# A change to a kernel

A Trainium2 kernel in raw Bass. Each change is traced through the code before it is run; then its result is given, and at the end why.

## The inputs

From the reference program:

~~~python
D_MODEL = 1024
BATCH = 1
SEQ = 512
DEPTH = 2
GRID_W = 64
CTX_LEN = 256
ROPE_THETA = 10000.0
EPS = 1e-6
NEG_INF = -1e30
Q_BLOCK = 128
D_FF = 4 * D_MODEL
MLA_HEADS = 8
MLA_NOPE = 64
MLA_ROPE = 32
MLA_V = 64
MLA_Q_RANK = 256
MLA_KV_RANK = 128
MLA_SCALE = (MLA_NOPE + MLA_ROPE) ** -0.5
DIFF_HEADS = 4
DIFF_HD = 64
DIFF_SCALE = DIFF_HD ** -0.5
GQA_HEADS = 8
GQA_KV_HEADS = 2
GQA_GROUP = GQA_HEADS // GQA_KV_HEADS
GQA_HD = 64
NA_HEADS = 8
NA_HD = 64
NA_WIN_ROWS = 8
NA_WIN_COLS = 16
NA_COL_CHUNK = 16
NA_COL_BAND = NA_COL_CHUNK + NA_WIN_COLS
HEAD_SCALE = GQA_HD ** -0.5
EVEN_SPLITS = (MLA_Q_RANK, MLA_KV_RANK, MLA_ROPE,
               DIFF_HEADS * 2 * DIFF_HD, DIFF_HEADS * 2 * DIFF_HD, DIFF_HEADS * 2 * DIFF_HD)
EVEN_IN = sum(EVEN_SPLITS)
EVEN_MIX = MLA_HEADS * MLA_V + DIFF_HEADS * 2 * DIFF_HD
ODD_IN = sum(ODD_SPLITS)
ODD_MIX = GQA_HEADS * GQA_HD + NA_HEADS * NA_HD
kernel_name = 'hybrid_flow_backbone'
_drawn_inputs = setup_inputs
def setup_inputs(seed: int = 0) -> dict:
    key = jax.random.key(seed)
    ks = jax.random.split(key, 22)
    n_even, n_odd = (DEPTH + 1) // 2, DEPTH // 2
    f32 = jnp.float32
    nrm = lambda k, shape: jax.random.normal(k, shape, f32)
    lin = lambda k, shape, fan_in: nrm(k, shape) * fan_in ** -0.5
    gain = lambda k, shape: 1.0 + 0.02 * nrm(k, shape)
    return {
        'x': nrm(ks[0], (BATCH, SEQ, D_MODEL)),
        'c': nrm(ks[1], (BATCH, D_MODEL)),
        'ctx': nrm(ks[2], (BATCH, CTX_LEN, D_MODEL)),
        'c_ctx': nrm(ks[3], (D_MODEL,)),
        'w_ada': lin(ks[4], (DEPTH, D_MODEL, 6 * D_MODEL), D_MODEL),
        'b_ada': 0.01 * nrm(ks[5], (DEPTH, 6 * D_MODEL)),
        'norm_g': gain(ks[6], (DEPTH, 4, D_MODEL)),
        'w_ff1': lin(ks[7], (DEPTH, D_MODEL, D_FF), D_MODEL),
        'w_ff2': lin(ks[8], (DEPTH, D_FF, D_MODEL), D_FF),
        'w_in_even': lin(ks[9], (n_even, D_MODEL, EVEN_IN), D_MODEL),
        'w_out_even': lin(ks[10], (n_even, EVEN_MIX, D_MODEL), EVEN_MIX),
        'mla_q_norm': gain(ks[11], (n_even, MLA_Q_RANK)),
        'mla_w_uq': lin(ks[12], (n_even, MLA_Q_RANK, MLA_HEADS * (MLA_NOPE + MLA_ROPE)), MLA_Q_RANK),
        'mla_kv_norm': gain(ks[13], (n_even, MLA_KV_RANK)),
        'mla_w_ukv': lin(ks[14], (n_even, MLA_KV_RANK, MLA_HEADS * (MLA_NOPE + MLA_V)), MLA_KV_RANK),
        'diff_lambda': 0.1 * nrm(ks[15], (n_even, 4, DIFF_HD)),
        'diff_subln': gain(ks[16], (n_even, 2 * DIFF_HD)),
        'w_in_odd': lin(ks[17], (n_odd, D_MODEL, ODD_IN), D_MODEL),
        'w_out_odd': lin(ks[18], (n_odd, ODD_MIX, D_MODEL), ODD_MIX),
        'gqa_qk_norm': gain(ks[19], (n_odd, 2, GQA_HD)),
        'na_rpb': 0.1 * nrm(ks[20], (n_odd, NA_HEADS, 2 * NA_WIN_ROWS - 1, 2 * NA_WIN_COLS - 1)),
    }
def setup_inputs(seed=0):
    import zlib
    import numpy as np
    out = dict(_drawn_inputs(seed))
    spreads = {}
    factors = {'b_ada': 2.724,
     'mla_q_norm': 8.0,
     'mla_kv_norm': 8.0,
     'diff_subln': 18.868,
     'gqa_qk_norm': 8.0,
     'na_rpb': 8.0}
    for name, (base, spread) in spreads.items():
        noise = np.random.default_rng([zlib.crc32(name.encode()), seed]).standard_normal(out[name].shape)
        drawn = base * np.exp(spread * noise) if base else spread * noise
        out[name] = __import__('jax').numpy.asarray(drawn.astype(out[name].dtype))
    for name, factor in factors.items():
        out[name] = (out[name] * factor).astype(out[name].dtype)
    return out
~~~

## The kernel

This version passes the check below. Parts that the changes do not touch are left out, as marked.

~~~python
from contextlib import ExitStack
import numpy as np
import concourse.bass as bass
from concourse import mybir
F32 = mybir.dt.float32
F32R = mybir.dt.float32r
BF16 = mybir.dt.bfloat16
I32 = mybir.dt.int32
ALU = mybir.AluOpType
ACT = mybir.ActivationFunctionType
AX = mybir.AxisListType
P = 128
D = 1024
KT = D // P
SEQ, CTX = 512, 256
TOK = SEQ + CTX
NT, NTL = TOK // P, SEQ // P
# ... lines 18 to 20 left out
UW = 256
UE = KT * UW
MLA_H, NOPE, ROPE, QH = 8, 64, 32, 96
MLA_SCALE = float(QH) ** -0.5
HEAD_SCALE = 0.125
LAM_INIT = 0.8 - 0.6
CHUNKS, CC, BAND = 4, 16, 32
BAND_START = [min(max(CC * j - 8, 0), GRID_W - BAND) for j in range(CHUNKS)]
EVEN_STARTS = [0, 256, 416, 672, 928, 1184, 1440, 1696]
# ... lines 30 to 35 stand in the diff
def attention_steps():
    return ([("mla", h, t) for h in range(MLA_H) for t in range(NT)]
            + [("diff", h, t) for h in range(4) for t in range(NT)])
def odd_rounds():
# ... lines 40 to 58 stand in the diff
    N_GQA, N_ODD = 32, len(rounds)
    N_GROUPS = N_GQA // 2 + N_ODD - N_GQA
    jobs = side_jobs()
# ... lines 62 to 73 stand in the diff
    loads_ff1 = len(loads)
    loads += [("ff", None)] * 32
    with ExitStack() as stack:
        sem = lambda name: stack.enter_context(nc.semaphore(name))
        at = [1152]
        def place(name, shape, dt, offset=None):
            size = int(np.prod(shape[1:])) * (2 if dt == BF16 else 4)
            if offset is None:
                offset = at[0]
                at[0] += (size + 31) // 32 * 32
            return nc.alloc_sbuf_tensor_at(name, shape, dt, offset=offset)
        KB = 1024
        raw = [place(f"raw{i}", [P, KT, UW], F32) for i in range(2)]
# ... lines 87 to 91 left out
        A = at[0]
# ... lines 93 to 95 left out
        xn = place("xn", [P, NT, D], F32)
        C = at[0]
# ... lines 98 to 119 left out
        prob1 = place("prob1", [P, 4, TOK], F32, A + 36 * KB)
        prob1_pair = place("prob1_pair", [P, 3, 2, 512], F32, A + 36 * KB)
        gqa_hi = place("gqa_hi", [P, 4, SEQ], F32R, C + 24 * KB)
        gqa_lo = place("gqa_lo", [P, 4, SEQ], F32R, H + 16 * KB)
        na_hi = place("na_hi", [P, 4, SEQ], F32R, A + 8 * KB)
# ... lines 125 to 130 stand in the diff
        tmp = place("tmp", [P, 4, 512], F32, S2)
        pT = place("pT", [P, 2, NT, P], F32, S2)
        pT1 = place("pT1", [P, 4, NT * P], F32, S2)
        pT1_pair = place("pT1_pair", [P, 3, 1024], F32, S2)
        sqj = place("sqj", [P, NT, UW], F32, S2)
        ckvT = place("ckvT", [P, TOK], F32, S2 + 6 * KB)
        nvc = place("nvc", [P, 2, 512], F32, G)
        junk = place("junk", [P, D], BF16, S2 + 8 * KB)
        junk2 = place("junk2", [P, UW], BF16, S2 + 9 * KB)
# ... lines 140 to 146 stand in the diff
        tabs = place("tabs", [P, NTL, T_END], F32)
        colv = place("colv", [P, C_END], F32)
        rowv = place("rowv", [P, 384], F32)
        mods = place("mods", [P, 96, 2], F32)
# ... lines 151 to 157 stand in the diff
        neglam = place("neglam", [P, 1], F32)
        ss = place("ss", [P, 24], F32)
        chv = place("chv", [P, 24], F32)
# ... lines 161 to 179 left out
        s_raw = [sem("raw_loaded0"), sem("raw_loaded1")]
# ... lines 181 to 207 left out
        s_jobf = sem("side_job_copied")
# ... lines 209 to 222 left out
        s_lo = sem("weights_lo_done")
# ... lines 224 to 235 left out
        s_vc = sem("vector_chain")
        s_gated = sem("output_gated")
# ... lines 238 to 243 stand in the diff
            tg_index[name] = len(tg_list)
            tg_list.append(name)
        def norm_groups(tag, nt):
            for s in range(2 if nt > NTL else 1):
# ... lines 248 to 268 left out
        for u, kind in enumerate(ODD_KINDS):
# ... lines 270 to 273 left out
        for half in range(2):
            group(("gate10", 0, half))
        norm_groups("pre11", NTL)
        for half in range(2):
# ... lines 278 to 283 left out
        def wait_group_copied(eng, n):
# ... lines 285 to 287 left out
            eng.wait_ge(s_tga if mine else s_tgd, sum(copied_by_scalar(i) == mine for i in range(n + 1)))
# ... lines 289 to 297 left out
        W_IN0, W_OUT0, W_FF0 = 0, 8, 12
# ... lines 299 to 311 left out
        for i, st in enumerate(steps[0]):
            s_first_[0, i] = count
            count += 2 if st[0] == "diff" else 1
        S_TOTAL = count
        T0 = {0: 0}
# ... lines 317 to 322 stand in the diff
        job_index = {("ada", a, 0): a for a in range(8)}
        job_index["flush", 7, 0] = job_count
        job_count += 1
# ... lines 326 to 328 left out
        for here in jobs:
# ... lines 330 to 335 left out
        for post, pre, nt in (("post00", "pre01", NT), ("post01", "pre10", NT), ("post10", "pre11", NTL),
                              ("post11", None, NTL)):
# ... lines 338 to 346 left out
        for post, pre, nt in ((None, "pre00", NT), ("post00", "pre01", NT), ("post01", "pre10", NT),
                              ("post10", "pre11", NTL), ("post11", None, NTL)):
# ... lines 349 to 359 left out
        for tag, layer in (("gate00", 0), ("gate01", 0), ("gate10", 1), ("gate11", 1)):
# ... lines 361 to 397 left out
        def odd_output(v, part):
            if v < N_GQA // 2:
                _, p, t, _ = rounds[2 * v]
                return (gqa_hi, gqa_lo)[part][:, p, P * t:P * t + P], None
            _, p, j, _ = rounds[v + N_GQA // 2]
# ... lines 403 to 409 left out
        def value_half(layer, i):
            kind, hd, _ = steps[layer][i]
# ... lines 412 to 419 left out
        def _(sp):
            sp.dma_start(colv[:, :], cols).then_inc(s_small, 16)
            sp.dma_start(rowv[:, :], rows.partition_broadcast(P)).then_inc(s_small, 16)
            sp.dma_start(kons[:, :], consts).then_inc(s_small, 16)
            sp.dma_start(tabs[:, :, :], tables.rearrange("(t p) n -> p t n", p=P)).then_inc(s_small, 16)
            def load_h(batches):
                for b in batches:
                    src = x[0, 2 * P * b:2 * P * b + 2 * P] if b < NTL // 2 else ctx[0]
                    sp.dma_start(h[:, 2 * b:2 * b + 2, :], src.rearrange("(t p) d -> p t d", p=P)).then_inc(s_x[b], 16)
            load_h(range(NTL // 2))
            for r in range(6):
                sp.dma_start(first_raw[r][:, :, :], loads[r][1]).then_inc(s_first[r], 16)
            def slot_free(r):
                if loads[r][0] == "bias":
# ... lines 434 to 439 stand in the diff
                if unit_before is not None:
                    sp.wait_ge(s_lo, unit_before + 1)
                src = (w_ff1 if kind == 1 else w_ff2)[layer][bass.ds(chunk * 2 + half, 1), :, :].rearrange("c p n -> p (c n)")
                sp.dma_start(raw[r % 2][:, :, :].rearrange("p k n -> p (k n)"), src).then_inc(s_raw[r % 2], 16)
            def band_moves():
                sp.wait_ge(s_gf, G_OUT1)
                for u in (7, 8):
                    for j in range(CHUNKS):
                        for i in range(4):
# ... lines 449 to 451 left out
                            sp.dma_start(dst, src).then_inc(s_band, 16)
            def straight(r0, r1):
                for r in range(r0, r1):
                    kind, src = loads[r]
                    if kind == "bias" and r == bias_raw[0]:
                        band_moves()
                    if r >= 8:
                        slot_free(r - 2)
                    if r == R_OUT0 + 2:
                        sp.wait_ge(s_s, S_TOTAL)
                        load_h(range(NT // 2))
                    dst = raw[r % 2][:, :, :]
# ... lines 464 to 469 stand in the diff
                def pair(c, dyn):
                    u = w0 + 2 + dyn
                    ff_load(layer, 1, c, 0, r0, u - 2)
                    ff_load(layer, 1, c, 1, r0 + 1, u - 1)
                    ff_load(layer, 2, c - 1, 0, r0, u)
                    ff_load(layer, 2, c - 1, 1, r0 + 1, u + 1)
                with sp.Fori(0, 6) as i:
                    pair(i + 1, i * 4)
                pair(7, 24)
                ff_load(layer, 2, 7, 0, r0, w0 + 28)
# ... lines 480 to 492 stand in the diff
                sp.dma_start(out[0, P * t:P * t + P, :], h[:, t, :]).then_inc(s_out, 16)
            sp.wait_ge(s_out, 16 * NTL)
        def wait_raw(eng, r):
            if r < 6:
                eng.wait_ge(s_first[r], 16)
            else:
                eng.wait_ge(s_raw[r % 2], 16 * (r // 2 - 2))
# ... lines 500 to 502 left out
        def _(pe):
# ... lines 504 to 509 left out
            def norm_transposes(tag, k, s):
                src = xn if tag.startswith("pre") else otok
                if tag.startswith("pre"):
                    pe.wait_ge(s_xn, XN[tag] + (NTL if s == 0 else NT))
# ... lines 514 to 762 left out
                def down(c_par, wpos, wdyn, mdone, mdyn, g0, gdyn, first=False):
                    pe.wait_ge(s_ulo, mdone + mdyn)
                    for half in range(2):
                        w = wpos + half
                        pe.wait_ge(s_lo, w + 1 + wdyn)
                        hi = whi[w % 2][:, :, :].rearrange("p k n -> p (k n)").rearrange("p (k n) -> p k n", n=512)
                        lo = wlo[w % 2][:, :, :].rearrange("p k n -> p (k n)").rearrange("p (k n) -> p k n", n=512)
                        for t in range(nt):
                            g = g0 + half * nt + t
                            if not (first and g - g0 < 4):
                                pe.wait_ge(s_f2f, g - 3 + gdyn)
                            a = slice(P * t, P * t + P)
                            for k in range(4):
                                u = 4 * c_par + k
                                last = three_pass(bank(g % 4), (uhi[:, u, a], ulo[:, u, a]),
                                                  (hi[:, k, :], lo[:, k, :]), k == 0, k == 3)
                            last.then_inc(s_f2, 1)
# ... lines 780 to 867 left out
            def output_projection(layer, w0, g):
# ... lines 869 to 884 left out
                pe.wait_ge(s_lo, w0 + 2)
# ... lines 886 to 890 left out
                for t in range(nt):
                    for u in (2, 3):
                        if t == 0:
                            pe.wait_ge(s_lo, w0 + u + 1)
# ... lines 895 to 898 left out
            wait_groups_before(pe, tg_index["gate00", 1, 1] + 1)
# ... lines 900 to 912 left out
        def group_out(name):
            tag = name[0]
            if tag in TS:
                k, s = name[1], name[2]
                n = SEQ if s == 0 else CTX
                layer, sub = int(tag[3]), int(tag[4])
                return (tmp[:, tg_index[name] % 4, 0:n], scl[:, layer, sub, k, s:s + 1],
                        mods[:, 48 * layer + 24 * sub + k, s:s + 1])
# ... lines 921 to 927 stand in the diff
            cols_ = span(s)
            if tag == "in0":
# ... lines 930 to 959 left out
        def unit_end(w):
# ... lines 961 to 975 left out
            f1b, f2b, per = (0, 0, 2 * nt) if layer == 0 else (32, 16 * NT, 2 * nt)
# ... lines 977 to 980 left out
            c, pos = (q - 2) // 4 + 1, (q - 2) % 4
# ... lines 982 to 987 left out
        def _(act):
# ... lines 989 to 1174 left out
            def odd_attention():
# ... lines 1176 to 1181 left out
                def exponentials(i):
# ... lines 1183 to 1187 left out
                    for m, dst in enumerate(parts):
                        c = 2 * (i % 4) + m
                        b0 = 1024 * (i % 2) + 512 * m
                        last = act.activation(dst, ps[:, b0:b0 + n], ACT.Exp, bias=nmax1[:, c:c + 1], scale=1.0,
                                              accum_out=rsum1[:, c:c + 1])
# ... lines 1193 to 1206 left out
            def output_projection(layer, w0, g0):
# ... lines 1208 to 1221 left out
                if layer == 0:
                    act.wait_ge(s_mod, 2)
# ... lines 1224 to 1228 left out
            def ff(layer):
                nt, f1b, f2b = steps_of_ff(layer)
                w0 = W_FF0 if layer == 0 else W_FF1
                width = TOK if layer == 0 else SEQ
                per = 2 * nt
                def hidden(m, dyn, free):
                    act.wait_ge(s_f1, m + 1 + dyn)
                    if m - f1b >= 2:
                        act.wait_ge(s_rsq, m - 1 + dyn)
# ... lines 1238 to 1243 left out
                    act.wait_ge(s_rsq, m + 1 + dyn)
                    if free is not None:
                        act.wait_ge(s_f2, free)
# ... lines 1247 to 1253 stand in the diff
                        if pos < 2:
                            for mt in range(2):
                                m = f1b + 4 * c + 2 * pos + mt
                                hidden(m, f1d, None if c < 2 else f2b + per * (c - 1) + f2d)
# ... lines 1258 to 1263 left out
                step(1)
                with act.Fori(0, 3) as i:
# ... lines 1266 to 1271 stand in the diff
                def summed(t, half):
                    if half:
                        act.wait_ge(s_f2f, f2b + 7 * per + 2 * t + 2)
                boundary(f"post{layer}1", "pre10" if layer == 0 else None, nt,
                         W_IN1 if layer == 0 else None, summed)
            act.wait_ge(s_small, 64)
            act.activation(sexp[:, :], colv[:, C_C:C_C + 2 * KT], ACT.Exp, scale=-1.0).then_inc(s_ac, 1)
            act.wait_ge(s_vc, 1)
            act.activation(lamt[:, :], lamt[:, :], ACT.Exp).then_inc(s_ac, 1)
            for b in range(NTL // 2):
                pre_squares("pre00", b)
            for a in range(8):
                side_copy(("ada", a, 0))
            side_copy(("flush", 7, 0))
            pre_squares("pre00", NT // 2 - 1)
            split_hi(W_IN0)
# ... lines 1288 to 1293 stand in the diff
                act.wait_ge(s_g, g + 1)
                if t < NT:
# ... lines 1296 to 1316 left out
        def _(pool):
# ... lines 1318 to 1322 left out
            def link(ins):
                links[0] += 1
                ins.then_inc(s_pool, 1)
                pool.wait_ge(s_pool, links[0])
            def chain(tag, b):
                pool.wait_ge(s_sq, sq_index[tag, 2 * b + 1] + 1)
                c0 = 2 * b + (8 if tag.startswith("pre") else 0)
# ... lines 1330 to 1363 left out
        def _(dve):
            vc = [0]
            posts = [0]
            def link(ins):
                vc[0] += 1
                ins.then_inc(s_vc, 1)
                dve.wait_ge(s_vc, vc[0])
# ... lines 1371 to 1375 left out
            def rsqrt_chain(c0, n, width, dst=None, signal=False):
# ... lines 1377 to 1379 left out
                for it in range(3):
# ... lines 1381 to 1383 left out
                    ins = dve.scalar_tensor_tensor(out=out_, in0=a, scalar=1.5, in1=y, op0=ALU.add, op1=ALU.mult)
# ... lines 1385 to 1388 left out
            def copy_group(name):
# ... lines 1390 to 1393 left out
                dst, scale, bias = group_out(name)
                src = group_in(name, dst)
                if is_split_group(name):
                    dve.wait_ge(s_hq, sum(is_split_group(g) for g in tg_list[:n + 1]))
                    if name[0] != "in1" and scale is None:
                        ins = dve.tensor_tensor(out_part(ulo, name), src, dst.bitcast(F32), ALU.subtract)
                    elif name[0] != "in1":
                        ins = dve.scalar_tensor_tensor(out=out_part(ulo, name), in0=src, scalar=scale,
                                                       in1=dst.bitcast(F32), op0=ALU.mult, op1=ALU.subtract)
                    elif ODD_KINDS[name[1]] == "gkv":
                        ins = dve.tensor_tensor(gklo[:, name[2], span(name[3])], src, dst.bitcast(F32), ALU.subtract)
                    else:
# ... lines 1406 to 1408 left out
                        ins = dve.scalar_tensor_tensor(out=gq2[0:64, e + 1, :], in0=src[64:P], scalar=scale,
                                                       in1=gq2[64:P, e + 1, :].bitcast(F32), op0=ALU.mult,
                                                       op1=ALU.subtract)
                    ins.then_inc(s_tgd, 1)
                    return
                if is_query_pair(name):
                    zeroed(dve, name)
                    dve.tensor_scalar(dst[0:64], src[0:64], scale, None, ALU.mult)
                    ins = dve.tensor_scalar(second_tile(name)[64:P], src[64:P], scale, None, ALU.mult)
                elif bias is not None:
                    ins = dve.tensor_scalar(dst, src, scale, bias, ALU.mult, ALU.add)
                elif scale is not None:
                    ins = dve.tensor_scalar(dst, src, scale, None, ALU.mult)
                else:
                    ins = dve.tensor_copy(dst, src)
                ins.then_inc(s_tgd, 1)
            def split_groups(tag, s):
                for k in range(KT + 2):
# ... lines 1427 to 1430 left out
                    if k >= 2:
                        n = tg_index[tag, k - 2, s]
                        width = SEQ if s == 0 else CTX
                        dve.wait_ge(s_thi, TS[tag] + KT * s + k - 1)
                        dve.tensor_tensor(alo[:, k - 2, span(s)], tmp[:, n % 4, 0:width],
# ... lines 1436 to 1442 stand in the diff
                if (post, b) in rstd_index:
                    dve.wait_ge(s_rstd, rstd_index[post, b] + 1)
                else:
                    rsqrt_chain(2 * b, 2, D, norm_rstd)
                dve.wait_ge(s_gated, res + 2 * b + 2)
                for t in (2 * b, 2 * b + 1):
                    dve.scalar_tensor_tensor(out=h[:, t, :], in0=xn[:, t, :], scalar=norm_rstd[:, t:t + 1],
                                             in1=h[:, t, :], op0=ALU.mult, op1=ALU.add).then_inc(s_res, 1)
            def boundary(post, pre, nt, next_unit, product):
                for t in range(nt):
                    product(t)
                    if t == 0:
                        wait_groups_before(dve, tg_index["gate" + post[4:], 0 if nt == NTL else 1, 1] + 1)
# ... lines 1456 to 1478 left out
            def modulation(lo_, hi_):
                link(dve.tensor_tensor(mods[:, lo_:hi_, :], mods[:, lo_:hi_, :],
                                       colv[:, C_B + lo_:C_B + hi_].unsqueeze(2).broadcast_to([P, hi_ - lo_, 2]),
                                       ALU.add))
            def gain(layer, i):
                return colv[:, C_G + 32 * layer + 8 * i:C_G + 32 * layer + 8 * i + 8].unsqueeze(2).broadcast_to([P, KT, 2])
            def scale_columns(layer, sub):
                m0 = 48 * layer + 24 * sub + 8
                return dve.scalar_tensor_tensor(out=scl[:, layer, sub, :, :], in0=mods[:, m0:m0 + 8, :], scalar=1.0,
                                                in1=gain(layer, 2 * sub), op0=ALU.add, op1=ALU.mult)
            def gate_columns(layer, sub):
                m0 = 48 * layer + 24 * sub + 16
                return dve.tensor_tensor(gcol[:, layer, sub, :, :], mods[:, m0:m0 + 8, :], gain(layer, 2 * sub + 1),
                                         ALU.mult)
# ... lines 1493 to 1529 left out
            def process_odd(u):
                kind = ODD_KINDS[u]
                nt = in1_tiles[u]
                dve.wait_ge(s_gf, G_IN1 + sum(in1_tiles[:u + 1]))
                if u == 0:
                    dve.wait_ge(s_tlo, TS["pre10"] + 2 * KT)
                if kind in ("gq", "gkv"):
# ... lines 1537 to 1548 left out
                    for t in range(nt):
                        one = stage[:, u % 2, t, 0:w].rearrange("p (b c) -> p b c", c=64)
                        ins = dve.tensor_tensor(one, one, gains, ALU.mult)
                        if t < nt - 1:
                            continue
                        link(ins)
# ... lines 1555 to 1566 stand in the diff
                    if groups_of[u]:
                        (process_even if layer == 0 else process_odd)(u)
                for fs in groups_of[n_units - 1]:
                    copy_group((f"in{layer}", n_units - 1) + fs)
            def attention(layer):
                def maxima(i):
                    kind, hd, t = steps[layer][i]
                    sc, _, _ = step_info(layer, i)
# ... lines 1575 to 1581 left out
                def combine(i):
                    _, vals, _ = step_info(layer, i)
# ... lines 1584 to 1590 left out
                    dve.scalar_tensor_tensor(out=prob[:, a, 0:w], in0=prob[:, b, 0:w], scalar=ratio[:, :],
                                             in1=prob[:, a, 0:w], op0=ALU.mult, op1=ALU.add).then_inc(s_pc, 1)
                def probs_a(i):
                    T = T0[layer] + i
                    _, vals, _ = step_info(layer, i)
                    dve.wait_ge(s_t, T + 1)
                    if T >= 2:
                        dve.wait_ge(s_pv, T - 1)
# ... lines 1599 to 1601 left out
                def output(i):
                    T = T0[layer] + i
                    kind = steps[layer][i][0]
                    _, vals, dst = step_info(layer, i)
# ... lines 1606 to 1609 left out
                    c0 = 0 if kind == "diff" else value_half(layer, i)
# ... lines 1611 to 1671 left out
            def rope_rows(hd):
                r0 = ROPE * (hd % 4)
                dve.tensor_copy(qslot[NOPE:QH, hd % 2, :], qrT[r0:r0 + ROPE, hd // 4, :]).then_inc(s_qr, 1)
# ... lines 1675 to 1686 left out
            def ff(layer):
                nt, f1b, f2b = steps_of_ff(layer)
                w0 = W_FF0 if layer == 0 else W_FF1
                width = TOK if layer == 0 else SEQ
                per = 2 * nt
                def hidden(m, dyn):
                    dve.wait_ge(s_relu, m + 1 + dyn)
                    if m - f1b >= 2:
                        dve.wait_ge(s_ulo, m - 1 + dyn)
                    dve.tensor_tensor(rsq[:, m % 2, 0:width], relu[:, m % 2, 0:width], relu[:, m % 2, 0:width],
                                      ALU.mult).then_inc(s_rsq, 1)
# ... lines 1698 to 1705 stand in the diff
                            dve.tensor_copy(dst, bank((g + t) % 4)).then_inc(s_f2f, 1)
                        else:
                            dve.wait_ge(s_f2f, g + t - per + 1 + dyn)
                            dve.tensor_tensor(dst, dst, bank((g + t) % 4), ALU.add).then_inc(s_f2f, 1)
                def step(c, i=0, n=0, first=False):
                    q = w0 + 2 + 4 * (c - 1)
# ... lines 1712 to 1722 stand in the diff
                split_lo(w0 + 2)
                for m in (2, 3):
                    hidden(f1b + m, 0)
                step(1, first=True)
# ... lines 1727 to 1732 stand in the diff
                for s in streams[layer]:
                    for half in range(2):
                        copy_group((f"gate{layer}1", s, half))
                def last_down(t):
                    for half in range(2):
                        g = f2b + 7 * per + 2 * t + half
                        dve.wait_ge(s_f2, g + 1)
                        dve.wait_ge(s_f2f, f2b + 6 * per + half * nt + t + 1)
                        dst = xn[:, t, 512 * half:512 * half + 512]
                        dve.tensor_tensor(dst, dst, bank(g % 4), ALU.add).then_inc(s_f2f, 1)
# ... lines 1743 to 1747 left out
            dve.tensor_tensor(prod, lam4[:, :, 0, :], lam4[:, :, 1, :], ALU.mult).then_inc(s_silu, 1)
# ... lines 1749 to 1753 left out
            dve.tensor_tensor(silu[:, :, :].rearrange("p a b -> p (a b)"), colv[:, C_C:C_C + 2 * KT], sexp[:, :],
                              ALU.mult).then_inc(s_silu, 1)
            dve.wait_ge(s_silu, 2)
            link(dve.memset(silu32[:, :, :], 0.0))
            dve.tensor_copy(silu32[:, :, 0:2], silu[:, :, :]).then_inc(s_silu, 1)
# ... lines 1759 to 1762 left out
            dve.wait_ge(s_jobf, 9)
            modulation(0, 16)
            scale_columns(0, 0).then_inc(s_mod, 1)
            dve.wait_ge(s_mod, 1)
# ... lines 1767 to 1772 stand in the diff
                mla_rope(stage[:, 0, t, :], t, MLA_H)
            stage_ready()
# ... lines 1775 to 1786 left out
            def diff_norm(s):
# ... lines 1788 to 1790 left out
                for t in tiles(s):
                    o4 = otok[:, t, 512:1024].rearrange("p (b c) -> p b c", c=P)
                    dve.tensor_tensor(o4, o4, rstd[:, 4 * t:4 * t + 4].unsqueeze(2).broadcast_to([P, 4, P]),
# ... lines 1794 to 1807 stand in the diff
                    diff_norm(0)
                if (k, s) == (0, 1):
# ... lines 1810 to 1829 left out
    return np.concatenate(parts, axis=-1).astype(np.float32)
def spread_bias(rpb):
# ... lines 1832 to 1835 left out
    for j in range(CHUNKS):
# ... lines 1837 to 1840 left out
        rows_ = np.broadcast_to(i[None, :] - r[:, None] + 7, seen.shape)
# ... lines 1842 to 1845 left out
def column_units(w, starts):
    rows = w.reshape(KT, P, w.shape[1])
    return np.stack([np.moveaxis(rows[:, :, c:c + UW], 0, 1).reshape(P, UE) for c in starts])
# ... lines 1849 to 1851 left out
def kernel(**inputs):
# ... lines 1853 to 1857 left out
    cols = np.concatenate([
        per_partition(a["norm_g"]), per_partition(a["b_ada"]), np.moveaxis(cc, 1, 0).reshape(P, -1),
        per_partition(a["mla_q_norm"][0]), per_partition(a["mla_kv_norm"][0]),
        per_partition(a["diff_subln"][0])], axis=1)
    rows = np.concatenate([a["diff_lambda"][0].reshape(-1), a["gqa_qk_norm"][0].reshape(-1)])
# ... lines 1863 to 1872 stand in the diff
        "w_out_even": column_units(a["w_out_even"][0], range(0, D, UW)), "w_uq": a["mla_w_uq"],
        "w_ukv": a["mla_w_ukv"], "w_in_odd": column_units(a["w_in_odd"][0], ODD_STARTS),
        "w_out_odd": column_units(a["w_out_odd"][0], range(0, D, UW))}
    nc = bacc.Bacc("TRN2", target_bir_lowering=False, num_devices=1, dynamic_dma_scratch_size=1024)
    feeds, args = {}, []
    for name, v in arrays.items():
        v = np.ascontiguousarray(v)
        feeds[f"in_{name}"] = v
        args.append(nc.dram_tensor(f"in_{name}", v.shape, mybir.dt.from_np(v.dtype), kind="ExternalInput").ap())
    args.append(nc.dram_tensor("out_h", (1, SEQ, D), F32, kind="ExternalOutput").ap())
    build(nc, *args)
    return run(nc, [feeds], core_ids=[0]).results[0]["out_h"]
~~~

## The check

Each version is built for the chip and then run in the instruction-level simulator with its race detector on. The run must end, and the outputs must be finite and agree with the reference within bounds. A version can fail by a data race, a semaphore race, a deadlock, NaN or inf, wrong values, a read of memory that it has not written, or a refusal by the build. The simulator fills memory that was never written with NaN and refuses most reads of bytes that still belong to an earlier tile.

## Change 1, to the kernel above

~~~diff
--- before.py
+++ after.py
@@ -30,6 +30,8 @@
 ODD_STARTS = [UW * u for u in range(9)]
 ODD_KINDS = ["gq", "gq", "gkv", "nq", "nq", "nk", "nk", "nv", "nv"]
 FF_CHUNKS = DFF // (2 * UW)
+ADA_FIRST, ADA_EARLY = 8, 12
+EARLY_OF_UNIT = [2, 2, 1, 1, 1, 1, 2, 2]
 C_G, C_B, C_C, C_QG, C_KG, C_SUB, C_END = 0, 64, 160, 176, 178, 179, 180
 K_ID, K_ONE, K_SEL, K_END = 0, 128, 256, 258
 T_CH, T_SH, T_CM, T_SM, T_END = 0, 32, 96, 112, 144
@@ -40,19 +42,9 @@
     return ([("gqa", p, t, m) for p in range(4) for t in range(NTL) for m in range(2)]
             + [("na", p, j, None) for j in range(CHUNKS) for p in range(4)])
 def side_jobs():
-    jobs, unit = [], 8
-    for kind, h, t in attention_steps():
-        here = []
-        if kind == "mla" and h + 1 < MLA_H and t < 4:
-            here.append(("head", h + 1, t))
-        elif unit < 48:
-            here.append(("ada", unit, 0))
-            unit += 1
-        jobs.append(here)
-    jobs[-1].append(("flush", 47, 0))
-    assert unit == 48
-    return jobs
-def build(nc, x, ctx, cols, rows, consts, tables, na_bias, w_ada, w_ff1, w_ff2, w_in_even,
+    return [[("head", h + 1, t)] if kind == "mla" and h + 1 < MLA_H and t < 4 else []
+            for kind, h, t in attention_steps()]
+def build(nc, x, ctx, cols, rows, consts, tables, na_bias, w_ada, w_ada_t, crow, w_ff1, w_ff2, w_in_even,
           w_out_even, w_uq, w_ukv, w_in_odd, w_out_odd, out):
     steps = [attention_steps()]
     rounds = odd_rounds()
@@ -62,12 +54,19 @@
     def unit(w, i):
         return w[i].rearrange("p (k n) -> p k n", k=KT)
     loads = [("ada", unit(w_ada, a)) for a in range(8)]
-    loads += [("s", unit(w_in_even, u)) for u in range(len(EVEN_STARTS))]
-    for here in jobs:
-        loads += [("ada", unit(w_ada, a)) for kind, a, _ in here if kind == "ada"]
+    loads += [("s", unit(w_in_even, u)) for u in range(2)]
+    early = 0
+    for u in range(len(EVEN_STARTS)):
+        for _ in range(EARLY_OF_UNIT[u]):
+            loads.append(("adat", unit(w_ada_t, early)))
+            early += 1
+        if u + 2 < len(EVEN_STARTS):
+            loads.append(("s", unit(w_in_even, u + 2)))
+    assert early == ADA_EARLY
     loads += [("s", unit(w_out_even, u)) for u in range(4)]
     loads_ff0 = len(loads)
-    loads += [("ff", None)] * 32
+    assert loads_ff0 % 2 == 0
+    loads += [("ff", None)] * 2 + [("ff", None), ("adat", None)] * 28 + [("ff", None)] * 2
     loads += [("s", unit(w_in_odd, u)) for u in range(len(ODD_STARTS))]
     loads += [("bias", na_bias[j].rearrange("p h k -> p (h k)")) for j in range(CHUNKS)]
     loads += [("s", unit(w_out_odd, u)) for u in range(4)]
@@ -125,6 +124,9 @@
         na_lo = place("na_lo", [P, 4, SEQ], F32R, B + 16 * KB)
         G = at[0]
         gate = place("gate", [P, 2, D], F32)
+        silu_rows = place("silu_rows", [P, 2, D], F32, G)
+        silu_exp = place("silu_exp", [P, 2, D], F32, C + 24 * KB)
+        gate_first = place("gate_first", [P, 2, D], F32, A + 24 * KB)
         S2 = at[0]
         relu = place("relu", [P, 2, TOK], F32)
         rsq = place("rsq", [P, 2, TOK], F32)
@@ -140,7 +142,11 @@
         rt1 = place("rt1", [P, UW], F32, S2 + 10 * KB)
         rt2 = place("rt2", [P, UW], F32, S2 + 11 * KB)
         modrow = [place("modrow0", [P, UW], F32, S2 + 10 * KB), place("modrow1", [P, UW], F32, S2 + 11 * KB)]
+        K3 = at[0]
         krT = place("krT", [32, TOK], F32)
+        ada_junk = place("ada_junk", [P, D], BF16, K3)
+        ada_acc = place("ada_acc", [P, 32], F32, K3 + 2 * KB)
+        ada_junk0 = place("ada_junk0", [P, D], BF16, C + 46 * KB)
         lam_prod = place("lam_prod", [P, P], F32, at[0] - 3 * KB)
         diag = place("diag", [P, 4, 4, P], F32, A)
         kons = place("kons", [P, K_END], F32)
@@ -151,7 +157,7 @@
         scl = place("scl", [P, 2, 2, KT, 2], F32)
         gcol = place("gcol", [P, 2, 2, KT, 2], F32)
         silu = place("silu", [P, KT, 2], F32)
-        silu32 = place("silu32", [P, KT, 32], F32, G)
+        silu32 = place("silu32", [P, KT, 32], F32, C + 45 * KB)
         sexp = place("sexp", [P, 2 * KT], F32)
         subc = place("subc", [P, 1], F32)
         lamt = place("lamt", [P, 2], F32)
@@ -238,6 +244,10 @@
         s_qr = sem("rope_rows_copied")
         s_mod = sem("mods_ready")
         s_silu = sem("silu_ready")
+        s_crow = sem("conditioning_rows_loaded")
+        s_srow = sem("silu_rows_ready")
+        s_ada = sem("modulation_unit_done")
+        s_mcopy = sem("modulation_columns_moved")
         tg_index = {}
         tg_list = []
         def group(name):
@@ -317,6 +327,7 @@
         raw_index = {"ff0": loads_ff0, "ff1": loads_ff1}
         raw_of_unit = [r for r, l in enumerate(loads) if l[0] in ("s", "ff")]
         raw_of_ada = [r for r, l in enumerate(loads) if l[0] == "ada"]
+        raw_of_adat = [r for r, l in enumerate(loads) if l[0] == "adat"]
         R_OUT0 = raw_of_unit[W_OUT0]
         bias_raw = [r for r, l in enumerate(loads) if l[0] == "bias"]
         job_count = 8
@@ -434,6 +445,8 @@
                     sp.wait_ge(s_bias, 4 * bias_raw.index(r) + 4)
                 elif loads[r][0] == "ada":
                     sp.wait_ge(s_job, job_index["ada", raw_of_ada.index(r), 0] + 1)
+                elif loads[r][0] == "adat":
+                    sp.wait_ge(s_ada, 4 * raw_of_adat.index(r) + 4)
                 else:
                     sp.wait_ge(s_lo, raw_of_unit.index(r) + 1)
             def ff_load(layer, kind, chunk, half, r, unit_before):
@@ -464,6 +477,27 @@
                     if kind == "bias":
                         dst = dst.rearrange("p k n -> p (k n)")
                     sp.dma_start(dst, src).then_inc(s_raw[r % 2], 16)
+            def ada_load(i, after_weights=False):
+                if after_weights:
+                    sp.wait_ge(s_lo, W_FF0 + 2)
+                else:
+                    sp.wait_ge(s_ada, i * 4)
+                src = w_ada_t[bass.ds(i, 1), :, :].rearrange("c p n -> p (c n)")
+                sp.dma_start(raw[1][:, :, :].rearrange("p k n -> p (k n)"), src).then_inc(s_raw[1], 16)
+            def ff_with_modulation(r0, w0):
+                ff_load(0, 1, 0, 0, r0, w0 - 2)
+                ff_load(0, 1, 0, 1, r0 + 1, w0 - 1)
+                def quad(c, dyn, first=False):
+                    u, i = w0 + 2 + dyn, ADA_EARLY + dyn
+                    for j, (kind, chunk, half) in enumerate(((1, c, 0), (1, c, 1), (2, c - 1, 0), (2, c - 1, 1))):
+                        ff_load(0, kind, chunk, half, r0, w0 if first and j == 0 else u + j - 1)
+                        ada_load(i + j, first and j == 0)
+                quad(1, 0, first=True)
+                with sp.Fori(0, 6) as i:
+                    quad(i + 2, i * 4 + 4)
+                ff_load(0, 2, 7, 0, r0, w0 + 29)
+                sp.wait_ge(s_ada, 4 * (ADA_EARLY + 28))
+                ff_load(0, 2, 7, 1, r0 + 1, None)
             def ff(layer, r0, w0):
                 ff_load(layer, 1, 0, 0, r0, w0 - 2)
                 ff_load(layer, 1, 0, 1, r0 + 1, w0 - 1)
@@ -480,13 +514,14 @@
                 ff_load(layer, 2, 7, 1, r0 + 1, w0 + 29)
             straight(6, 8)
             load_h([NT // 2 - 1])
+            sp.dma_start(silu_rows[:, :, :].rearrange("p s n -> p (s n)"), crow.partition_broadcast(P)).then_inc(s_crow, 16)
             straight(8, 10)
             sp.wait_ge(s_job, 8)
             sp.dma_start(wuq[:, :, :], w_uq[0].rearrange("(k p) n -> p k n", p=P)).then_inc(s_mlaw, 16)
             sp.dma_start(wukv[:, :], w_ukv[0]).then_inc(s_mlaw, 16)
             straight(10, loads_ff0)
-            ff(0, loads_ff0, W_FF0)
-            straight(loads_ff0 + 32, loads_ff1)
+            ff_with_modulation(loads_ff0, W_FF0)
+            straight(loads_ff0 + 60, loads_ff1)
             ff(1, loads_ff1, W_FF1)
             for t in range(NTL):
                 sp.wait_ge(s_res, RES["11"] + t + 1)
@@ -921,7 +956,8 @@
             if tag == "out0":
                 return out_part(uhi, name), subc[:, 0:1] if name[1] >= 4 else None, None
             if tag.startswith("gate"):
-                return gate[:, name[1], 512 * name[2]:512 * name[2] + 512], None, None
+                rows_ = gate_first if tag == "gate00" else gate
+                return rows_[:, name[1], 512 * name[2]:512 * name[2] + 512], None, None
             if tag == "qr":
                 return qrT[:, name[1], span(name[2])], MLA_SCALE, None
             u, f, s = name[1:]
@@ -1247,7 +1283,7 @@
                     act.activation(uhi[:, m % 8, 0:width], rsq[:, m % 2, 0:width], ACT.Copy).then_inc(s_uhi, 1)
                 def step(c, i=0, n=0):
                     q = w0 + 2 + 4 * (c - 1)
-                    f1d, f2d, rawd = i * (4 * n), i * (per * n), i * (32 * n)
+                    f1d, f2d, rawd = i * (4 * n), i * (per * n), i * ((64 if layer == 0 else 32) * n)
                     for pos in range(4):
                         nxt = q + pos + 1
                         split_hi(nxt, 0, f1d if pos in (1, 2) or (pos == 0 and c == 1) else f2d, rawd)
@@ -1266,6 +1302,8 @@
                     step(2, i, 2)
                     step(3, i, 2)
                 split_hi(w0 + 31)
+                if layer == 0:
+                    act.wait_ge(s_mod, 3)
                 for s in streams[layer]:
                     for half in range(2):
                         copy_group((f"gate{layer}1", s, half))
@@ -1288,6 +1326,8 @@
             act.wait_ge(s_mod, 1)
             split_groups("pre00", 0)
             split_groups("pre00", 1)
+            act.wait_ge(s_crow, 16)
+            act.activation(silu_exp[:, :, :], silu_rows[:, :, :], ACT.Exp, scale=-1.0).then_inc(s_srow, 1)
             input_projection(0, W_IN0, G_IN0)
             for t in range(2 * NT):
                 g = G_QR + t
@@ -1436,7 +1476,8 @@
                                           ahi[:, k - 2, span(s)].bitcast(F32), ALU.subtract).then_inc(s_tlo, 1)
             def times_gate(post, t):
                 dve.wait_ge(s_sq, sq_index[post, t] + 1)
-                dve.tensor_tensor(xn[:, t, :], xn[:, t, :], gate[:, 0 if t < NTL else 1, :],
+                rows_ = gate_first if post == "post00" else gate
+                dve.tensor_tensor(xn[:, t, :], xn[:, t, :], rows_[:, 0 if t < NTL else 1, :],
                                   ALU.mult).then_inc(s_gated, 1)
             def residual(post, b):
                 res = RES[post[4:]]
@@ -1555,12 +1596,29 @@
                     for t in range(NTL):
                         head_rope(u % 2, t, nb)
                 stage_ready()
+            modsf = mods[:, :, :].rearrange("p c s -> p (c s)")
+            def modulation_product(slot, piece, dst, scratch):
+                mt, s = divmod(piece, 2)
+                weights = raw[slot][:, :, :].rearrange("p k n -> p (k n)").rearrange("p (m n) -> p m n", m=2)
+                return dve.scalar_tensor_tensor(out=scratch[:, :], in0=weights[:, mt, :], scalar=1.0,
+                                                in1=silu_rows[:, s, :], op0=ALU.mult, op1=ALU.mult, accum_out=dst)
+            def early_modulation(i):
+                r = raw_of_adat[i]
+                wait_raw(dve, r)
+                for piece in range(4):
+                    c = 4 * (ADA_FIRST + i) + piece
+                    if i or piece:
+                        dve.wait_ge(s_ada, 4 * i + piece)
+                    modulation_product(r % 2, piece, modsf[:, c:c + 1], ada_junk0).then_inc(s_ada, 1)
             def input_projection(layer, w0):
                 n_units = 8 if layer == 0 else 9
                 groups_of = inproj0 if layer == 0 else inproj1
                 for u in range(n_units):
                     if u + 1 < n_units:
                         split_lo(w0 + u + 1)
+                    if layer == 0:
+                        for i in range(sum(EARLY_OF_UNIT[:u]), sum(EARLY_OF_UNIT[:u + 1])):
+                            early_modulation(i)
                     if u >= 1:
                         for fs in groups_of[u - 1]:
                             copy_group((f"in{layer}", u - 1) + fs)
@@ -1698,8 +1756,15 @@
                     dve.wait_ge(s_uhi, m + 1 + dyn)
                     dve.tensor_tensor(ulo[:, m % 8, 0:width], rsq[:, m % 2, 0:width],
                                       uhi[:, m % 8, 0:width].bitcast(F32), ALU.subtract).then_inc(s_ulo, 1)
-                def down(g, half, dyn, first=False):
+                def modulation_step(i, piece, dyn, dst):
+                    if piece == 0:
+                        dve.wait_ge(s_raw[1], 16 * (raw_of_adat[ADA_EARLY + i] // 2 - 2) + dyn * 64)
+                    dve.wait_ge(s_ada, 4 * (ADA_EARLY + i) + piece + dyn * 16)
+                    modulation_product(1, piece, dst, ada_junk).then_inc(s_ada, 1)
+                def down(g, half, dyn, first=False, between=None):
                     for t in range(nt):
+                        if between is not None and 1 <= t < 5:
+                            between(t - 1)
                         dve.wait_ge(s_f2, g + t + 1 + dyn)
                         dst = xn[:, t, 512 * half:512 * half + 512]
                         if first:
@@ -1712,11 +1777,20 @@
                     f1d, f2d = i * (4 * n), i * (per * n)
                     for pos in range(4):
                         split_lo(q + pos + 1, i * (4 * n))
+                        unit_i = 4 * (c - 1) + pos
+                        c0 = 4 * (ADA_FIRST + ADA_EARLY + unit_i) if first else 4 * (unit_i - 4)
+                        def piece(j):
+                            dst = (modsf if first else ada_acc)[:, c0 + j:c0 + j + 1]
+                            modulation_step(unit_i, j, i * n, dst)
                         if pos < 2:
                             for mt in range(2):
                                 hidden(f1b + 4 * c + 2 * pos + mt, f1d)
+                                if layer == 0:
+                                    piece(2 * mt)
+                                    piece(2 * mt + 1)
                         else:
-                            down(f2b + per * (c - 1) + nt * (pos - 2), pos - 2, f2d, first)
+                            down(f2b + per * (c - 1) + nt * (pos - 2), pos - 2, f2d, first,
+                                 piece if layer == 0 else None)
                 split_lo(w0 + 1)
                 for m in (0, 1):
                     hidden(f1b + m, 0)
@@ -1727,6 +1801,18 @@
                 with dve.Fori(0, 3) as i:
                     step(2, i, 2)
                     step(3, i, 2)
+                    if layer == 0:
+                        dve.wait_ge(s_ada, 4 * (ADA_EARLY + 12) + i * 32)
+                        dve.tensor_copy(modsf[:, bass.ds(i * 32 + 96, 32)], ada_acc[:, :]).then_inc(s_mcopy, 1)
+                if layer == 0:
+                    dve.wait_ge(s_mcopy, 3)
+                    modulation(40, 96)
+                    link(scale_columns(1, 0))
+                    link(scale_columns(1, 1))
+                    link(gate_columns(1, 0))
+                    link(gate_columns(1, 1))
+                    gate_columns(0, 1).then_inc(s_mod, 1)
+                    dve.wait_ge(s_mod, 3)
                 dve.wait_ge(s_f1, f1b + 32)
                 gate_diagonals(f"gate{layer}1", layer, 1)
                 split_lo(w0 + 31)
@@ -1767,6 +1853,10 @@
             split_lo(W_IN0)
             split_groups("pre00", 0)
             split_groups("pre00", 1)
+            dve.wait_ge(s_srow, 1)
+            link(dve.tensor_scalar(silu_exp[:, :, :], silu_exp[:, :, :], 1.0, None, ALU.add))
+            link(dve.reciprocal(silu_exp[:, :, :], silu_exp[:, :, :]))
+            link(dve.tensor_tensor(silu_rows[:, :, :], silu_rows[:, :, :], silu_exp[:, :, :], ALU.mult))
             input_projection(0, W_IN0)
             dve.wait_ge(s_gf, G_QR + NT)
             for t in range(NTL):
@@ -1794,14 +1884,10 @@
                                       ALU.mult)
                 stage_ready()
             def later_modulation():
-                dve.wait_ge(s_jobf, job_count)
-                modulation(16, 96)
-                for layer, sub in ((0, 1), (1, 0), (1, 1)):
-                    link(scale_columns(layer, sub))
-                for layer in range(2):
-                    for sub in range(2):
-                        last = gate_columns(layer, sub)
-                last.then_inc(s_mod, 1)
+                dve.wait_ge(s_ada, 4 * ADA_EARLY)
+                modulation(16, 40)
+                link(scale_columns(0, 1))
+                gate_columns(0, 0).then_inc(s_mod, 1)
                 dve.wait_ge(s_mod, 2)
             for k, s in norm_list("out0"):
                 if (k, s) == (4, 0):
@@ -1863,10 +1949,13 @@
     rows_of = np.arange(P) % 32
     selects = np.stack([rows_of == 0, rows_of == 1], axis=1)
     consts = np.concatenate([np.eye(P), np.ones((P, P)), selects], axis=1).astype(np.float32)
+    ada_rows = np.stack([a["w_ada"][u // 24][:, UW * (u % 24):UW * (u % 24) + UW].T.reshape(2, P, D).transpose(1, 0, 2)
+                         .reshape(P, 2 * D) for u in range(ADA_FIRST, 48)])
     arrays = {
         "x": a["x"], "ctx": a["ctx"], "cols": cols, "rows": rows, "consts": consts, "tables": shape_tables(),
         "na_bias": spread_bias(a["na_rpb"][0]),
-        "w_ada": np.concatenate([column_units(w, range(0, 6 * D, UW)) for w in a["w_ada"]]),
+        "w_ada": column_units(a["w_ada"][0], range(0, ADA_FIRST * UW, UW)), "w_ada_t": ada_rows,
+        "crow": np.concatenate([a["c"][0], a["c_ctx"]]),
         "w_ff1": np.stack([column_units(w, range(0, DFF, UW)) for w in a["w_ff1"]]),
         "w_ff2": np.stack([row_units(w) for w in a["w_ff2"]]),
         "w_in_even": column_units(a["w_in_even"][0], EVEN_STARTS),
~~~

### Trace

1. Hunks in order.
- Constants `ADA_EARLY = 12`, `EARLY_OF_UNIT`. `side_jobs` keeps only head jobs. `loads` is reordered and has a new kind `adat`.
- Placements: `silu_rows` at G, `silu_exp` at C+24K, `gate_first` at A+24K, `ada_junk`/`ada_acc` at K3, `ada_junk0` at C+46K, `silu32` at C+45K.
- New semaphores `s_crow`, `s_srow`, `s_ada`, `s_mcopy`.
- SP: an `adat` case in `slot_free`, `ff_with_modulation`, the `crow` load.
- `gate00` goes to `gate_first`. ACT: `rawd` is 64 per step, wait on `s_mod` 3, an Exp.
- DVE: `early_modulation`, `modulation_step`, the `ada_acc` copy, the late modulation, shortened `later_modulation`.
- Host: `ada_rows`, `crow`.

2. Load table by hand. ada is r0-7; s0, s1 are r8, r9; adat0,1 r10,11; s2 r12; adat2,3 r13,14; s3 r15; adat4 r16; s4 r17; adat5 r18; s5 r19; adat6 r20; s6 r21; adat7 r22; s7 r23; adat8-11 r24-27; out r28-31. So `loads_ff0` is 32, even. ff0 has 2+56+2 = 60 entries, ending at r91. `straight(loads_ff0 + 60, ...)` starts at 92, the old 60+32.

3. Does the early part deadlock? r10 waits `s_lo` 1 and r11 waits `s_lo` 2. DVE at u=0 runs `split_lo(1)` first, then adat0,1. r12 waits `s_ada` 4, r13 waits 8, r14 waits `s_lo` 3. At u=1, `split_lo(2)` uses r12, then adat2,3 use r13,14. Middle: r20 waits for adat5 (`s_ada` 24), r21 for `s_lo` 6; u=4 does `split_lo(5)`, then adat6. Last: r26, r27 wait for adat8, adat9, and u=7 consumes them. Every load waits only on work earlier in DVE order. `s_ada` ends at 48, which `later_modulation` awaits.

4. Unit parity no longer follows load parity (s3 sits at r15, s4 at r17, both slot 1). Do `split_hi`/`split_lo` pick `raw` by load number? Those bodies are left out, so it stays open; `raw_of_unit` exists and gives load numbers.

5. SP in ff0. Unit w0 is r32 and w0+1 is r33; units w0+2..29 use slot 0 at even r34..88; w0+30 is r90; w0+31 is r91. First quad: the slot 0 load waits `s_lo` w0+1. ada 12 waits `s_lo` w0+2, so slot 1 is released. j=1 waits for unit w0+2; ada 13 waits `s_ada` 52. In `Fori` trip 0, u = w0+6 and j=0 waits on unit w0+5, with ada index 16. Last trip (5): u = w0+26, ada 36..39. Then w0+30 waits for w0+29, and w0+31 waits `s_ada` 160 = 4*40.

6. Can DVE and SP lock each other there? DVE pos 0 of step 1: `split_lo(w0+3)` needs j=1, issued after ada 12, which needs only `split_lo(w0+1)`. The four pieces bring `s_ada` from 48 to 52. Pos 1 wants w0+4, behind ada 13 (wait 52). Pos 2 wants w0+5, behind ada 14 (56). Pos 3 wants w0+6, behind ada 15 (60), and pos 2 supplies its four pieces at t=1..4 of nt=6. Last, c=7 pos 3: unit w0+30 lies behind ada 39 (wait 156), met by pos 2. No cycle.

7. Counts. The adat 12+i load is r=35+2i, so the wait is 16*(15+i); a loop trip adds 8 slot 1 loads = 128 = dyn 2*64. `s_ada` adds 32 a trip = 2*16. ACT `rawd`: 64*2 = 128 a trip, eight slot 0 loads. At i=2, step 3, pos 3, static unit w0+14 is r58, count 27, plus 16 gives 43 = 90//2-2. These agree. After a trip the copy waits 4*24+32i: adats 0..23+8i are done.

8. Columns. Flat index 4*unit + 2*mt + s matches `mods` [chunk, s]. Early units 8..19 fill chunks 16..39, and `modulation(16, 40)` covers gate (0,0) and shift/scale (0,1). Step 1 fills units 20..23, columns 80..95. Trips copy 32 columns at 96, 128, 160, ending at 192. `modulation(40, 96)` follows `s_mcopy` 3. Host: `.T.reshape(2, P, D).transpose(1, 0, 2)` gives [p, mt, k], matching `(m n)` with m=2; `crow` puts `c` at s=0.

9. Does the next trip overwrite `ada_acc` while the copy still reads it? Piece 0 comes after `hidden`, whose `s_uhi` wait depends on ACT using an `rsq` which DVE wrote after that copy. The Trainium skill gives DVE strict FIFO, so the copy is over. The same-engine read after write at the copy is covered by the explicit `s_ada` wait, since VectorE program order alone does not make it safe.

10. `silu_rows` lifetime. DMA, then ACT waits `s_crow` 16, DVE waits `s_srow` 1, and three `link`s order the silu steps. `gate` shares G: gate00 now goes to `gate_first`, and `times_gate` reads it for post00. The gate01 copies follow `s_mod` 3 on ACT and the products in DVE order. `s_mod` reaches 3 only after the `s_mcopy` and `s_ada` waits; gate (0,1) is computed before `gate_diagonals`. `nvc` at G belongs to the odd layer.

11. Scratch. `ada_junk` 2048 B plus `ada_acc` 128 B fit `krT`'s 3072 B, which attention is through with before ff0. Product reuse of either junk buffer waits for the previous piece. `silu_exp`, `silu32`, `ada_junk0` and `gate_first` lie over C and A, whose owners are in left-out lines; `diag` at A is also written around gating, which is consistent with a dead A. Not decidable further.

12. Operands: `scalar_tensor_tensor` takes SBUF inputs from partition 0, so no quadrant mismatch; the accumulator is F32 and only the discarded product is BF16. Removed `s_jobf` wait: `mods` no longer comes from late side jobs, and `s_ada` replaces it. No top-level space is added.

13. Weighing: counts, slots and columns agree on first, middle and last trips. The riskiest new access is the slot 1 `adat` reload during ff0, closed by `sp.wait_ge(s_ada, i * 4)` and, for the first one, `s_lo` W_FF0+2. Residual risk is aliasing in C and A and the unseen `raw` selection. The forecast is a pass.

Verdict before the run: it passes the check (chance of passing: 77 in 100).

### Result

The version passed the check. It also gave the right result on a Trainium2 chip.

## Why change 1 passed

A near version failed with a data race:

~~~text
RaceCondition: Single-core race (core 0)
WRITE(ada_junk0_115) without proper synchronization with prior op WRITE(ada_junk0_115) which is DVE instruction #42, but this WRITE is only synchronized with DVE instructions through #40.
[cut]
~~~

From that version to this one (the hunks that bear on the fault; 4 others are left out):

~~~diff
--- before.py
+++ after.py
@@ -497,5 +497,5 @@
                     quad(i + 2, i * 4 + 4)
                 ff_load(0, 2, 7, 0, r0, w0 + 29)
-                sp.wait_ge(s_ada, ADA_EARLY + 28)
+                sp.wait_ge(s_ada, 4 * (ADA_EARLY + 28))
                 ff_load(0, 2, 7, 1, r0 + 1, None)
             def ff(layer, r0, w0):
@@ -1608,6 +1608,7 @@
                 for piece in range(4):
                     c = 4 * (ADA_FIRST + i) + piece
-                    last = modulation_product(r % 2, piece, modsf[:, c:c + 1], ada_junk0)
-                last.then_inc(s_ada, 1)
+                    if i or piece:
+                        dve.wait_ge(s_ada, 4 * i + piece)
+                    modulation_product(r % 2, piece, modsf[:, c:c + 1], ada_junk0).then_inc(s_ada, 1)
             def input_projection(layer, w0):
                 n_units = 8 if layer == 0 else 9
@@ -1756,10 +1757,9 @@
                     dve.tensor_tensor(ulo[:, m % 8, 0:width], rsq[:, m % 2, 0:width],
                                       uhi[:, m % 8, 0:width].bitcast(F32), ALU.subtract).then_inc(s_ulo, 1)
-                def modulation_step(i, piece, dyn_raw, dst):
+                def modulation_step(i, piece, dyn, dst):
                     if piece == 0:
-                        dve.wait_ge(s_raw[1], 16 * (raw_of_adat[ADA_EARLY + i] // 2 - 2) + dyn_raw)
-                    ins = modulation_product(1, piece, dst, ada_junk)
-                    if piece == 3:
-                        ins.then_inc(s_ada, 1)
+                        dve.wait_ge(s_raw[1], 16 * (raw_of_adat[ADA_EARLY + i] // 2 - 2) + dyn * 64)
+                    dve.wait_ge(s_ada, 4 * (ADA_EARLY + i) + piece + dyn * 16)
+                    modulation_product(1, piece, dst, ada_junk).then_inc(s_ada, 1)
                 def down(g, half, dyn, first=False, between=None):
                     for t in range(nt):
@@ -1885,5 +1885,5 @@
                 stage_ready()
             def later_modulation():
-                dve.wait_ge(s_ada, ADA_EARLY)
+                dve.wait_ge(s_ada, 4 * ADA_EARLY)
                 modulation(16, 40)
                 link(scale_columns(0, 1))
~~~

The easiest place to break is the discarded product. All four pieces of a unit write one scratch tile on the Vector engine: `ada_junk0` early, back to back, and `ada_junk` in the feed-forward, where other Vector work stands between some of them. In `early_modulation` the lines `dve.wait_ge(s_ada, 4 * i + piece)` and `.then_inc(s_ada, 1)` on every product put each write behind the completion of the one before. `modulation_step` does the same with `4 * (ADA_EARLY + i) + piece + dyn * 16`.

The near version incremented only after the last product (`last.then_inc(s_ada, 1)`) and waited on nothing between pieces. The message names that: a WRITE of `ada_junk0` meets DVE instruction #42, also a WRITE of it, while ordered only through #40. The pair is likely two neighbouring products.

The rule comes from the message: two writes of the same bytes by two Vector instructions need a completion wait or an explicit drain between them. A skill page adds that the pipeline drain is not a data-visibility fence, but it measures only read-after-write. `ada_junk` had the same shape in the near version; its race is not run.

With four increments per unit, the early phase ends at 48 and the whole at 160, the values that `4 * ADA_EARLY` and `4 * (ADA_EARLY + 28)` wait for. Chip harm from the near version is not run; the raced bytes are never read.

The trace in hindsight. The forecast was right. The inference in step 9 holds. Recounted: `loads_ff0` 32, 60 entries, 48 and 160 on `s_ada`, 43 for the last slot count, columns 80 to 95 and then 96 to 192. The deciding fact is in step 11, "waits for the previous piece", but it takes one short sentence and quotes no line, and step 13 ranks the slot 1 reload as riskiest instead. In step 9 "strict FIFO" alone would not show that "the copy is over", because queue order does not show that an earlier instruction has completed; what orders the copy before the next products is its chain through `s_rsq` and `s_uhi`, since the message shows that issue order alone is not accepted. Step 4 (`raw` selection) and step 11 (tiles over C and A) rested on left-out lines; the passing run settles both for this program.

To carry over. When a change adds back-to-back Vector instructions whose unwanted output goes to one shared scratch tile, check that each waits for the previous one's completion, and recount every wait on that semaphore in increments per instruction.
